# A change to a kernel

A Trainium2 kernel in raw Bass. Each change is traced through the code before it is run; then its result is given, and at the end why.

## The inputs

From the reference program:

~~~python
D_MODEL = 1024
BATCH = 1
SEQ = 1024
DEPTH = 2
N_EVEN = (DEPTH + 1) // 2
N_ODD = DEPTH // 2
MLA_HEADS = 8
MLA_NOPE = 64
MLA_ROPE = 32
MLA_V = 64
MLA_Q_RANK = 256
MLA_KV_RANK = 128
MLA_COLS = MLA_Q_RANK + MLA_KV_RANK + MLA_ROPE
MLA_SCALE = (MLA_NOPE + MLA_ROPE) ** -0.5
Q_BLOCK = 128
GDN_HEADS = 8
GDN_DK = 64
GDN_DV = 64
GDN_CONV = 4
GDN_CHUNK = 64
GDN_QKV = GDN_HEADS * (2 * GDN_DK + GDN_DV)
GDN_COLS = GDN_QKV + 2 * GDN_HEADS + GDN_HEADS * GDN_DV
HY_IN = MLA_COLS + GDN_COLS
HY_MIX = MLA_HEADS * MLA_V + GDN_HEADS * GDN_DV
RET_HEADS = 8
RET_DK = D_MODEL // RET_HEADS
RET_DV = 2 * D_MODEL // RET_HEADS
RET_CHUNK = 128
RET_IN = RET_HEADS * (2 * RET_DK + 2 * RET_DV)
RET_MIX = RET_HEADS * RET_DV
N_GROUPS = 4
EXPERTS_PER_GROUP = 8
N_EXPERTS = N_GROUPS * EXPERTS_PER_GROUP
TOP_K_IN_GROUP = 2
EXPERT_FF = 512
MOE_BLOCK = 128
ROPE_BASE = 10000.0
LN_EPS = 1e-5
RMS_EPS = 1e-6
DEEPNORM_ALPHA = (2.0 * DEPTH) ** 0.25
N_MOD = 6
~~~

The reference program's inputs, by name, type and shape:

~~~text
x: float32 [1, 1024, 1024]
c: float32 [1, 1024]
positions: int32 [1, 1024]
ada_w: float32 [2, 1024, 6144]
ada_b: float32 [2, 6144]
ln_mix_g: float32 [2, 1024]
ln_mix_b: float32 [2, 1024]
ln_ffn_g: float32 [2, 1024]
ln_ffn_b: float32 [2, 1024]
hy_w_in: float32 [1, 1024, 2480]
mla_q_norm: float32 [1, 256]
mla_w_uq: float32 [1, 256, 768]
mla_kv_norm: float32 [1, 128]
mla_w_ukv: float32 [1, 128, 1024]
gdn_conv_w: float32 [1, 4, 1536]
gdn_a_log: float32 [1, 8]
gdn_dt_bias: float32 [1, 8]
gdn_norm: float32 [1, 64]
hy_w_out: float32 [1, 1024, 1024]
ret_w_in: float32 [1, 1024, 6144]
ret_gn_g: float32 [1, 2048]
ret_gn_b: float32 [1, 2048]
ret_w_out: float32 [1, 2048, 1024]
moe_w_group: float32 [2, 1024, 4]
moe_b_group: float32 [2, 4]
moe_w_expert: float32 [2, 1024, 32]
moe_b_expert: float32 [2, 32]
moe_w_gate: float32 [2, 32, 1024, 512]
moe_w_up: float32 [2, 32, 1024, 512]
moe_w_down: float32 [2, 32, 512, 1024]
~~~

## The kernel

This version passes the check below. Parts that the changes do not touch are left out, as marked.

~~~python
import math
from contextlib import ExitStack
import numpy as np
import concourse.bass as bass
from concourse import mybir
from concourse.alu_op_type import AluOpType as ALU
P = 128
D = 1024
T = 1024
NT = T // P
KD = D // P
DEPTH = 2
NMOD = 6
# ... lines 14 to 17 left out
HEADS = 8
QR, KVR, ROPE, NOPE, VD = 256, 128, 32, 64, 64
QD = NOPE + ROPE
MLA_COLS = QR + KVR + ROPE
MLA_SCALE = QD ** -0.5
GD = 64
CONV = 4
QKV = HEADS * 3 * GD
CT = QKV // P
HY_IN = MLA_COLS + QKV + 2 * HEADS + HEADS * GD
RDK, RDV = 128, 256
RET_MIX = HEADS * RDV
NG, EPG = 4, 8
NE = NG * EPG
FF = 512
PAIRS = 2 * T
NBLK = PAIRS // P + NE
QUAD = 4
NFREQ = RDK // 2
# ... lines 37 to 42 stand in the diff
AX = mybir.AxisListType
class Chain:
    def __init__(self, eng, sem, base=0):
        self.eng, self.sem, self.base, self.n = eng, sem, base, 0
    def mark(self, ins):
        ins.then_inc(self.sem, 1)
        self.n += 1
    def do(self, ins):
        self.mark(ins)
        self.eng.wait_ge(self.sem, self.base + self.n)
class Program:
    def __init__(self, nc, io):
        self.nc, self.io = nc, io
        self.keep = ExitStack()
        self.stages, self.left, self.cleared = 0, [], []
    def sb(self, ctx, name, shape, dt=F32):
        return ctx.enter_context(self.nc.sbuf_tensor(name, shape, dt))
    def ps(self, ctx, name, shape, dt=F32):
        return ctx.enter_context(self.nc.psum_tensor(name, shape, dt))
    def sems(self, ctx, tag, *names):
        while self.cleared and self.cleared[0][0] < self.stages:
            for h in self.cleared.pop(0)[1]:
                self.nc.release_semaphore(h)
        got = [self.nc.alloc_semaphore(f"{tag}_{n}") for n in names]
        ctx.callback(self.left.extend, got)
        return got
# ... lines 69 to 81 left out
        return ctx.enter_context(self.nc.Block(no_gpsimd_drain=True))
# ... lines 83 to 85 left out
def constants(g, x, hw):
    nc, io = g.nc, g.io
    k = g.keep
    g.ident = g.sb(k, "ident", [P, P])
    g.ones = g.sb(k, "ones", [P, P])
    g.upto = g.sb(k, "upto", [P, P])
    g.before = g.sb(k, "before", [P, P])
    g.future = g.sb(k, "future", [P, P])
    g.futureT = g.sb(k, "futureT", [P, P])
    g.cos = g.sb(k, "cos", [P, NT, NFREQ])
    g.sin = g.sb(k, "sin", [P, NT, NFREQ])
    g.cols = g.sb(k, "cols", [P, P])
# ... lines 98 to 105 left out
    with ExitStack() as ctx:
        iota_i = g.sb(ctx, "iota_i", [P, P], I32)
        tok_i = g.sb(ctx, "tok_i", [P, NT], I32)
        counted, = g.sems(ctx, "c", "counted")
# ... lines 110 to 115 left out
        turn = g.sb(ctx, "turn", [P, NT, NFREQ])
# ... lines 117 to 119 left out
        pv = g.ps(ctx, "pv", [P, 512])
        pm = g.ps(ctx, "pm", [P, 512])
        (vec_in, pos_in, consts, posf, angs, rope_arg, ropes, turned, colsok, cactok, added, freqs, parts,
         weighed) = g.sems(
            ctx, "c", "vec_in", "pos_in", "consts", "posf", "angs", "rope_arg", "ropes", "turned", "colsok", "cactok",
            "added", "freqs", "parts", "weighed")
        w_in = g.sems(ctx, "c", *[f"w_in{i}" for i in range(FIRST * KD)])
        block = g.stage(ctx)
        @block.sync
        def _(sp):
            sp.dma_start(rows[NV:NV + KD, :], io["c"].rearrange("b (k p) -> (b k) p", p=P)).then_inc(vec_in, 16)
            sp.dma_start(rows[0:NV, :], io["ada_b"].rearrange("l (n p) -> (l n) p", p=P)).then_inc(vec_in, 16)
            sp.dma_start(rows[NV + KD:NV + KD + 2, :],
                         io["mla_q_norm"].rearrange("a (k p) -> (a k) p", p=P)).then_inc(vec_in, 16)
            sp.dma_start(rows[NV + KD + 2:NV + KD + 3, :], io["mla_kv_norm"]).then_inc(vec_in, 16)
            sp.dma_start(crow[:, :], io["gdn_conv_w"].rearrange("a j (m p) -> (a j m) p", p=P)).then_inc(vec_in, 16)
            for kk in range(KD):
                for v in range(FIRST):
                    sp.dma_start(wada[:, v, kk, :], ada_panel(io, v, kk)).then_inc(w_in[v * KD + kk], 16)
            for t in range(NT):
                sp.dma_start(g.xin[:, t, :], x[t * P:(t + 1) * P, :]).then_inc(g.x_in, 16)
            hw.loads(sp, io)
        @block.gpsimd
        def _(pool):
# ... lines 144 to 160 left out
            inv = 1.0 / (np.float32(10000.0) ** (np.arange(NFREQ, dtype=np.float32) / np.float32(NFREQ)))
            for i in range(NFREQ):
                pool.memset(freq[:, i:i + 1], float(inv[i])).then_inc(freqs, 1)
# ... lines 164 to 171 left out
        def _(pe):
            pe.wait_ge(consts, 9)
            pe.wait_ge(vec_in, 5 * 16)
            pe.transpose(pv[:, 0:NV + KD + 3], rows[0:NV + KD + 3, :], g.ident[0:NV + KD + 3, 0:NV + KD + 3])\
                .then_inc(turned, 1)
            pe.transpose(pv[:, P:P + CONV * CT], crow[:, :], g.ident[0:CONV * CT, 0:CONV * CT]).then_inc(turned, 1)
            pe.wait_ge(cactok, 1)
            for kk in range(KD):
                pe.wait_ge(w_in[kk], 16)
# ... lines 181 to 194 left out
        def _(dve):
            dve.wait_ge(turned, 2)
            dve.tensor_copy(g.cols[:, 0:NV + KD + 3], pv[:, 0:NV + KD + 3]).then_inc(colsok, 1)
            dve.tensor_copy(g.convw[:, :, :], pv[:, P:P + CONV * CT]).then_inc(colsok, 1)
# ... lines 199 to 218 left out
            for kk in range(KD):
                dve.wait_ge(w_in[KD + kk], 16)
# ... lines 221 to 234 left out
        def _(act):
            act.wait_ge(colsok, 1)
            act.activation(g.cact[:, :], g.cols[:, NV:NV + KD], ACT.Silu).then_inc(cactok, 1)
            for n, table in enumerate((g.sin, g.cos)):
                act.wait_ge(rope_arg, n + 1)
                act.activation(table[:, :, :], table[:, :, :], ACT.Sin).then_inc(ropes, 1)
    g.qnorm = g.cols[:, NV + KD:NV + KD + 2]
    g.kvnorm = g.cols[:, NV + KD + 2:NV + KD + 3]
class Turn:
    def __init__(self, g, ctx, tag, layer, which):
        self.g = g
        self.pt = [g.ps(ctx, f"{tag}_pt{i}", [P, 512]) for i in range(2)]
        self.turned, self.act_out, self.dve_out = g.sems(ctx, tag, "turned", "act_out", "dve_out")
        self.shift, self.scale = g.mod[:, layer, 3 * which, :], g.mod[:, layer, 3 * which + 1, :]
    def tensor(self, pe, t, z):
        for half, out in enumerate((self.act_out, self.dve_out)):
# ... lines 251 to 256 left out
    def scalar(self, act, t, out):
        act.wait_ge(self.turned, 2 * t + 1)
        for kk in range(4):
            ins = act.activation(out[:, kk, :], self.pt[0][:, kk * P:(kk + 1) * P], ACT.Identity,
                                 bias=self.shift[:, kk:kk + 1], scale=self.scale[:, kk:kk + 1])
# ... lines 262 to 272 left out
        block = g.stage(ctx)
        @block.tensor
        def _(pe):
            pe.wait_ge(g.x_in, 16 * NT)
            for t in range(NT):
                tiles[t % 2].tensor(pe, t // 2, g.xin[:, t, :])
        @block.scalar
        def _(act):
            for t in range(NT):
                tiles[t % 2].scalar(act, t // 2, g.columns(t))
        @block.vector
        def _(dve):
            for t in range(NT):
                tiles[t % 2].vector(dve, t // 2, g.columns(t))
# ... lines 287 to 290 left out
        sb = lambda name, shape: g.sb(ctx, "gd_" + name, shape)
# ... lines 292 to 302 left out
        self.w_in = g.sems(ctx, "gc", "w_in0", "w_in1")
        self.cols = g.io["hy_w_in"][0].rearrange("(k p) n -> p k n", p=P)[:, :, MLA_COLS:MLA_COLS + QKV]
    def load(self, sp, m):
        sp.dma_start(self.w[m % 2][:, :, :], self.cols[:, :, m * P:(m + 1) * P]).then_inc(self.w_in[m % 2], 16)
def gdn_convolve(g, o, d, cw):
    nc, io = g.nc, g.io
    H = HEADS
    NQK = 2 * H * GD // P
    with ExitStack() as ctx:
        w, w_in = cw.w, cw.w_in
# ... lines 313 to 332 left out
        block = g.stage(ctx)
        flat = lambda t: t[:, :, :].rearrange("p t h -> p (t h)")
        @block.sync
        def _(sp):
            sp.dma_start(dtb[:, :], io["gdn_dt_bias"].partition_broadcast(P)).then_inc(vec_in, 16)
            sp.dma_start(alog[:, :], io["gdn_a_log"].partition_broadcast(P)).then_inc(vec_in, 16)
            sp.dma_start(onorm[:, :], io["gdn_norm"].partition_broadcast(P)).then_inc(vec_in, 16)
            for m in range(2, CT):
                sp.wait_ge(proj, m - 1)
                cw.load(sp, m)
            sp.wait_ge(blanked, 1)
            for k in range(2):
                for u in range(2):
                    sp.dma_start(d.inv_dram[k][u], blank[:, :]).then_inc(cleared, 16)
            sp.wait_ge(rowsd, 1)
            sp.dma_start(d.rows_dram, rows[:, :]).then_inc(rows_out, 16)
            sp.wait_ge(rows_out, 16)
            sp.wait_ge(cleared, 64)
        @block.gpsimd
        def _(pool):
            pool.memset(eps[:, :], RMS_EPS)
            pool.memset(pair[:, :], 0.0).then_inc(made, 1)
            pool.wait_ge(made, 1)
            for i in range(2):
                pool.memset(pair[64 * i:64 * i + 64, 64 * i:64 * i + 64], 1.0).then_inc(made, 1)
                pool.wait_ge(made, 2 + i)
            pool.wait_ge(made, 3)
            pool.memset(blank[:, :], 0.0).then_inc(blanked, 1)
            pool.wait_ge(vec_in, 48)
            for t in range(NT):
                gt = o.gate[:, t, :].rearrange("p (h d) -> p h d", d=GD)
                pool.tensor_tensor(gt, gt, bc(onorm[:, :].unsqueeze(1), [P, H, GD]), ALU.mult).then_inc(gained, 1)
# ... lines 365 to 395 left out
        def _(dve):
# ... lines 397 to 437 left out
            def normal(m):
                dve.wait_ge(rnd, m + 1)
                dve.scalar_tensor_tensor(out=d.qkvT[:, m, :], in0=d.qkvT[:, m, :], scalar=GD ** -0.5 if m < NQK // 2 else 1.0,
                                         in1=rn[m % 2][:, :], op0=ALU.mult, op1=ALU.mult).then_inc(normed, 1)
# ... lines 442 to 490 left out
        self.w_in, self.gate_w_in = g.sems(ctx, "hi", "w_in", "gate_w_in")
# ... lines 492 to 498 left out
def hybrid_inputs(g, o, hw):
    nc, io = g.nc, g.io
# ... lines 501 to 503 left out
    with ExitStack() as ctx:
        wa, wg, w_in, gate_w_in = hw.wa, hw.wg, hw.w_in, hw.gate_w_in
# ... lines 506 to 508 left out
        latT = o.latT
# ... lines 510 to 525 left out
        modone, ffn_turned, ffn_kept, ffn_out, ffn_in = g.sems(
            ctx, "hi", "modone", "ffn_turned", "ffn_kept", "ffn_out", "ffn_in")
        ada_in = g.sems(ctx, "hi", *[f"ada_in{i}" for i in range(KD)])
        block = g.stage(ctx)
# ... lines 530 to 533 left out
        def _(sp):
            sp.dma_start(wq[:, :, :], io["mla_w_uq"][0].rearrange("(k p) n -> p k n", p=P)).then_inc(w2_in, 16)
            sp.dma_start(wv[:, :, :], io["mla_w_ukv"][0].rearrange("p (h n) -> p h n", h=HEADS)).then_inc(w2_in, 16)
            for v in range(FIRST, NVEC):
                for kk in range(KD):
                    if v > FIRST:
                        sp.wait_ge(added, (v - FIRST - 1) * KD + kk + 1)
                    sp.dma_start(o.mixT[:, kk, :], ada_panel(io, v, kk)).then_inc(ada_in[kk], 16)
# ... lines 542 to 548 left out
        STEPS = (NVEC - FIRST) * KD
# ... lines 550 to 553 left out
        def _(pe):
# ... lines 555 to 560 left out
            pe.wait_ge(w_in, 2 * 16)
# ... lines 562 to 596 left out
            for layer in range(DEPTH):
                at = (layer * NMOD + 3) * KD
# ... lines 599 to 604 left out
            for t in range(NT):
# ... lines 606 to 615 left out
                for c0, c1 in ((0, 480), (480, 768)):
                    at = 0 if c0 == 0 else 512
                    for kk in range(2):
                        mm = pe.matmul(pq[b][:, at:at + c1 - c0], latT[:, kk, t * P:(t + 1) * P], wq[:, kk, c0:c1],
                                       start=(kk == 0), stop=(kk == 1))
                mm.then_inc(qd, 1)
        @block.scalar
        def _(act):
# ... lines 624 to 626 left out
            for t in range(NT):
                act.wait_ge(copied, t + 1)
                for j, (a, b) in enumerate(((0, QR), (QR, QR + KVR))):
                    if j or t:
                        act.wait_ge(squared, 2 * t + j)
                    act.activation(junk[:, 0:b - a], lat[:, t, a:b], ACT.Square,
                                   accum_out=ss[:, t, j:j + 1]).then_inc(squared, 1)
# ... lines 634 to 636 left out
            act.activation(rs[:, :, :], rs[:, :, :], ACT.Exp, scale=-0.5).then_inc(rsd, 1)
            for n, (part, half) in enumerate(GROUPS):
                act.wait_ge(latTd, n + 1)
                gain = g.qnorm[:, part:part + 1] if part < 2 else g.kvnorm
                act.activation(latT[:, part, half * 512:(half + 1) * 512], pa[n % 2][:, :], ACT.Copy,
                               scale=gain).then_inc(latTok, 1)
            for half in range(2):
                act.wait_ge(krTd, half + 1)
                act.copy(o.krT[:, half * 512:(half + 1) * 512], pg[half][0:ROPE, :]).then_inc(krTok, 1)
            for t in range(NT):
                act.wait_ge(vd, t + 1)
                act.copy(o.v[:, t, :], pa[t % 2][:, :]).then_inc(vok, 1)
        @block.vector
        def _(dve):
            for t in range(NT):
                dve.wait_ge(proj, t + 1)
                dve.tensor_copy(lat[:, t, :], pa[t % 2][:, 0:NA]).then_inc(copied, 1)
                for n in range(t * PER, (t + 1) * PER):
                    v, kk = FIRST + n // KD, n % KD
                    dve.wait_ge(ada_in[kk], 16 * (v - FIRST + 1))
                    if kk == 0:
                        if v >= FIRST + 2:
                            dve.wait_ge(weighed, v - FIRST - 1)
                        dve.tensor_scalar(sums[v % 2], o.mixT[:, kk, :], g.cact[:, kk:kk + 1], None, ALU.mult)\
                            .then_inc(added, 1)
                    else:
                        dve.wait_ge(added, n)
                        dve.scalar_tensor_tensor(out=sums[v % 2], in0=o.mixT[:, kk, :],
# ... lines 665 to 667 left out
            dve.tensor_tensor(mod_flat[:, FIRST * KD:], pq[0][:, FIRST * KD:NVEC * KD], g.cols[:, FIRST * KD:NVEC * KD],
# ... lines 669 to 676 left out
            for j, n in enumerate((QR, KVR)):
# ... lines 678 to 690 left out
            for t in range(NT):
                for j, (a, b) in enumerate(((0, QR), (QR, QR + KVR))):
# ... lines 693 to 698 left out
            for t in range(NT):
                dve.wait_ge(qd, t + 1)
                for c0, heads in ((0, range(0, 5)), (512, range(5, 8))):
                    n = len(heads)
                    src = pq[t % 2][:, c0:c0 + n * QD].rearrange("p (h d) -> p h d", d=QD)
                    dst = o.q[:, t, heads[0]:heads[0] + n, :]
                    cos = bc(g.cos[:, t, 0:NFREQ:4].unsqueeze(1), [P, n, HR])
                    sin = bc(g.sin[:, t, 0:NFREQ:4].unsqueeze(1), [P, n, HR])
                    last = Chain(dve, qrope, ch.n)
                    rope(last, dst[:, :, NOPE:NOPE + HR], dst[:, :, NOPE + HR:QD], src[:, :, NOPE:NOPE + HR],
                         src[:, :, NOPE + HR:QD], cos, sin, qt[0][:, 0:n, :], qt[1][:, 0:n, :])
                    ch.n += last.n
                    ch.do(dve.tensor_copy(dst[:, :, 0:NOPE], src[:, :, 0:NOPE]))
# ... lines 712 to 860 stand in the diff
    W = H * GD
    with ExitStack() as ctx:
        sb = lambda name, shape, dt=F32: g.sb(ctx, "dr_" + name, shape, dt)
        ring = lambda name, n, shape: [sb(f"{name}{i}", shape) for i in range(n)]
        unit = sb("unit", [64, B, B])
        dec = ring("dec", 2, [P, H, C])
        eh = ring("eh", 2, [P, H // 2, C])
        LT, AT = ring("LT", 3, [P, H, C]), ring("AT", 3, [P, H, C])
        kdec, v = ring("kdec", 4, [P, H, GD]), ring("v", 3, [P, H, GD])
        U, X, XT = ring("U", 2, [64, B, B]), ring("X", 2, [64, B, B]), ring("XT", 2, [64, B, B])
        outer = sb("outer", [64, 64])
# ... lines 872 to 880 left out
        bank = [g.ps(ctx, f"dr_b{i}", [P, 512]) for i in range(8)]
        names = ("masks units zeroed diffd decayd hexp turnk turnv kdecd vd ltm ltd atm atd solved turnedx lms "
                 "qgd kgd pmm pmd tw wt tsub ssub low12 s12d kgm xd qgm txm vnd om kvm std osq ossum ossd ori orsd yd yT "
                 "mixd step blank").split()
        S = dict(zip(names, g.sems(ctx, "dr", *names)))
        grow_in, h_in, low_out, u_in, inv_out, inv_in = (
            g.sems(ctx, "dr", f"{n}0", f"{n}1") for n in ("grow_in", "h_in", "low_out", "u_in", "inv_out", "inv_in"))
        block = g.stage(ctx)
# ... lines 889 to 891 left out
        tok = lambda c: slice(c * C, (c + 1) * C)
        grow = d.rows_dram.rearrange("(c h) t -> c h t", h=H)
        growh = d.rows_dram.rearrange("(c m i) t -> c i m t", m=H // 2, i=2)
        def part(h):
            return slice(64 * (h % 2), 64 * (h % 2) + 64)
# ... lines 897 to 899 left out
        def blocks(n, b, k):
            at = B * (k % 4)
            return d.inv_dram[n][b][B * k:B * k + B, :].rearrange("j (h c) -> h j c", c=64)[:, :, at:at + B]
        @block.sync
        def _(sp):
# ... lines 905 to 915 left out
            def low_parts(c):
# ... lines 917 to 920 left out
                for k in range(8):
                    at = B * k
                    sp.dma_start(d.low_dram[b].rearrange("(k h) (j t) -> k j h t", h=H, t=B)[k],
                                 LT[c % 3][B * k:B * k + B, :, at:at + B]).then_inc(low_out[b], 16)
# ... lines 925 to 930 left out
            def inverse_out(c):
# ... lines 932 to 935 left out
                for k in range(8):
                    sp.dma_start(blocks(0, b, k), X[b][H * k:H * k + H, :, :]).then_inc(inv_out[b], 16)
# ... lines 938 to 963 left out
        def _(pool):
# ... lines 965 to 970 left out
            def solve(c):
# ... lines 972 to 975 left out
                pool.tensor_copy(X[b][:, :, :], unit[:, :, :]).then_inc(S["units"], 1)
# ... lines 977 to 989 left out
                pool.tensor_copy(XT[b][:, :, :], X[b][:, :, :].rearrange("p j t -> p t j")).then_inc(S["turnedx"], 1)
                pool.wait_ge(S["turnedx"], c + 1)
            def joins(c):
                pool.wait_ge(S["blank"], 4)
                pool.wait_ge(S["ltd"], 2 * c + 2)
                for k in range(2):
# ... lines 996 to 998 left out
                    for at in range(0, P, 2 * n):
                        to = at % 64 + n
                        if at:
                            pool.wait_ge(S["lms"], 6 * c + 4 * k + at // (2 * n))
# ... lines 1003 to 1021 left out
        def _(pe):
# ... lines 1023 to 1030 left out
            def first_products(l, k):
# ... lines 1032 to 1037 left out
                quarters(bank[0], LM[k][l % 2], Td[l % 2]).then_inc(S["pmm"], 1)
            def second_products(l, k):
# ... lines 1040 to 1044 left out
                quarters(bank[0], Sd[l % 2], Pm).then_inc(S["tw"], 1)
                quarters(bank[2], Pm, Sd[l % 2]).then_inc(S["wt"], 1)
# ... lines 1047 to 1083 left out
            def solved_values(r):
                wait("xd", 2 * r + 2)
                wait("s12d", r + 1)
                for h in range(H):
                    for i in range(2):
                        q = slice(64 * i, 64 * i + 64)
                        mm = pe.matmul(bank[7][q, h * GD:(h + 1) * GD], SF[r % 2][:, h, q], x[:, h, :], start=True, stop=True,
                                       skip_group_check=True)
                mm.then_inc(S["txm"], 1)
            def scores(b, src, done):
                if src:
                    wait("kdecd", b)
                    wait("vd", b)
                else:
                    wait("ltd", 2 * b + 2)
                for h in range(H):
                    mm = pe.matmul(bank[4 + h % 2][:, h // 2 * C:(h // 2 + 1) * C], d.qkvT[part(h), 4 + h // 2, tok(b)],
                                   d.qkvT[part(h), src + h // 2, tok(b)], start=True, stop=True)
                mm.then_inc(S[done], 1)
# ... lines 1103 to 1157 left out
        def _(act):
# ... lines 1159 to 1163 left out
            def values(b):
                wait("turnv", b + 1)
                if b >= 3:
                    wait("xd", 2 * (b - 2))
                act.copy(f8(v[b % 3]), bank[5][:, :]).then_inc(S["vd"], 1)
# ... lines 1169 to 1336 left out
        self.mixT = g.sb(ctx, "mixT0", [P, KD, T])
# ... lines 1338 to 1340 left out
        self.latT = g.sb(ctx, "latT", [P, 3, T])
        self.krT = g.sb(ctx, "krT", [ROPE, T])
        self.v = g.sb(ctx, "mla_v", [P, NT, HEADS * VD])
        self.q = g.sb(ctx, "mla_q", [P, NT, HEADS, QD])
class ResidualNorm:
    def __init__(self, g, ctx, tag, x_dram, out_dram, layer, gate, gain, bias, NX, NZ, turn):
        self.NX, self.NZ, self.turn = NX, NZ, turn
# ... lines 1348 to 1350 left out
        sb = lambda name, shape: g.sb(ctx, f"{tag}_{name}", shape)
# ... lines 1352 to 1362 left out
        self.S = dict(zip(names, g.sems(ctx, tag, *names)))
# ... lines 1364 to 1393 left out
        for half in range(2):
# ... lines 1395 to 1410 left out
        S, z = self.S, self.z[t % self.NZ]
# ... lines 1412 to 1422 left out
        for half in range(2):
# ... lines 1424 to 1429 left out
        S, r = self.S, self.rstd[:, t:t + 1]
# ... lines 1431 to 1436 left out
        S, z = self.S, self.z[t % self.NZ]
# ... lines 1438 to 1441 left out
    def scalar(self, act):
        S = self.S
        for t in range(NT):
# ... lines 1445 to 1448 left out
            act.activation(z[:, :], z[:, :], ACT.Identity, bias=self.nmr[:, t:t + 1],
                           scale=self.rstd[:, t:t + 1]).then_inc(S["normed"], 1)
# ... lines 1451 to 1456 left out
        S, z = self.S, self.z[t % self.NZ]
# ... lines 1458 to 1461 left out
class Router:
    N = NG + NE
    def __init__(self, g, ctx, tag, layer):
        self.g, self.io, self.layer = g, g.io, layer
        right = lambda name, shape: ctx.enter_context(g.nc.sbuf_tensor(f"{tag}_{name}", shape, F32, side="right"))
        self.w, self.bias = right("w", [P, KD, self.N]), right("bias", [P, self.N])
        self.L = right("L", [P, NT, self.N])
        self.w_in, self.b_in, self.sums, self.copied, self.back, self.done = g.sems(
            ctx, tag, "w_in", "b_in", "sums", "copied", "back", "done")
    def loads(self, sp):
        io, layer = self.io, self.layer
# ... lines 1473 to 1479 left out
    def sum_tiles(self, pe, bank, first, last, turn):
# ... lines 1481 to 1484 left out
        cols = slice(first * P, last * P)
# ... lines 1486 to 1488 left out
    def copy_tiles(self, act, n, out, bank, first, last):
        cols = slice(first * P, last * P)
# ... lines 1491 to 1503 left out
def mix_out(g, tag, mixT, nk, w, x_dram, out_dram, layer, router):
    nc, io = g.nc, g.io
    with ExitStack() as ctx:
        turn = Turn(g, ctx, f"{tag}t", layer, 1)
# ... lines 1508 to 1510 left out
        py = [g.ps(ctx, f"{tag}_py{i}", [P, D]) for i in range(3)]
        logit_rows = rn.diag[0:router.N, :, :].rearrange("n k p -> n (k p)")
        proj, = g.sems(ctx, tag, "proj")
        w_in = g.sems(ctx, tag, *[f"w_in{i}" for i in range(nk // 4)])
        block = g.stage(ctx)
# ... lines 1516 to 1518 left out
        def _(sp):
            for c in range(nk // 4):
                sp.dma_start(ws[:, 4 * c:4 * c + 4, :], wr[:, 4 * c:4 * c + 4, :]).then_inc(w_in[c], 16)
            router.loads(sp)
            rn.traffic(sp)
# ... lines 1524 to 1551 left out
        def _(dve):
            rn.gate_diag(dve)
            rn.vector(dve, proj, py)
            router.add_bias(dve, py[0])
        @block.scalar
        def _(act):
            rn.gate_copy(act, py[2])
            rn.scalar(act)
            router.copy_tiles(act, 1, logit_rows, early, 0, 4)
            router.copy_tiles(act, 2, logit_rows, early, 4, NT - 2)
            rn.turn.scalar(act, NT - 1, g.columns(NT - 1))
            router.copy_tiles(act, 4, logit_rows, late, NT - 2, NT)
        @block.gpsimd
        def _(pool):
            for t in range(NT):
                rn.pool(pool, t)
class RetentionWeights:
    def __init__(self, g, ctx):
        self.w = [ctx.enter_context(g.nc.sbuf_tensor(f"ret_w{u}", [P, KD, 2 * RDK + 2 * RDV], F32, side="right"))
                  for u in range(2)]
        self.w_in = g.sems(ctx, "ret", "w_in0", "w_in1")
        w_dram = g.io["ret_w_in"][0].rearrange("(k p) n -> p k n", p=P)
        self.parts = []
        at = off = 0
        for width in (RDK, RDK, RDV, RDV):
            cols = w_dram[:, :, at:at + HEADS * width].rearrange("p k (h n) -> p k h n", n=width)
# ... lines 1578 to 1581 left out
        for off, width, cols in self.parts:
# ... lines 1583 to 1586 left out
def retention(g, mixT, rw):
    nc, io = g.nc, g.io
    STEPS = HEADS * NT
# ... lines 1590 to 1593 left out
    with ExitStack() as ctx:
        sb = lambda name, shape, dt=F32: g.sb(ctx, f"ret_{name}", shape, dt)
        w, w_in = rw.w, rw.w_in
        gain = sb("gain", [P, HEADS, RDV])
        bias = sb("bias", [P, HEADS, RDV])
# ... lines 1599 to 1609 left out
        scores = [sb(f"scores{i}", [P, P]) for i in range(2)]
# ... lines 1611 to 1623 left out
        S = dict(zip(names, g.sems(ctx, "ret", *names)))
        block = g.stage(ctx)
        before = lambda s: max(s, 0)
        after = lambda s: s + 1
        @block.sync
        def _(sp):
            for h in range(2, HEADS):
                sp.wait_ge(S["gates"], (h - 1) * NT)
                rw.load(sp, h)
# ... lines 1633 to 1649 left out
        def _(pe):
# ... lines 1651 to 1666 left out
            def turn(s):
                pe.wait_ge(S["roped"], 6 * s + 6)
                pe.wait_ge(S["turnc"], before(s))
                for i in range(2):
                    mm = pe.transpose(p_turn[:, i * P:(i + 1) * P], qkr[s % 4][:, i, :], g.ident[:, :])
                mm.then_inc(S["turned"], 1)
# ... lines 1673 to 1763 left out
            dve.tensor_scalar(decay[:, 0, :], decay[:, 0, :], RDK ** -0.5, None, ALU.mult).then_inc(S["exps"], 1)
# ... lines 1765 to 1821 left out
def route(g, tag, r, layer, ew, L, x_dram):
    nc, io = g.nc, g.io
    BIG = 99.0
    NH = 4
    with ExitStack() as ctx:
        sb = lambda name, shape, dt=F32: g.sb(ctx, f"{tag}_{name}", shape, dt)
# ... lines 1828 to 1842 left out
        nb, cum, zero, more = (sb(n, [P, NE]) for n in "nb cum zero more".split())
# ... lines 1844 to 1849 left out
        B = sb("B", [P, 2, NT, NBLK])
# ... lines 1851 to 1862 left out
        S = dict(zip(names, g.sems(ctx, tag, *names)))
        block = g.stage(ctx)
        @block.sync
        def _(sp):
            ew.first_loads(sp)
        @block.gpsimd
        def _(pool):
            pool.memset(zero[:, :], 0.0).then_inc(S["zeroed"], 1)
            pool.memset(C[:, :, 0], 0.0).then_inc(S["zeroed"], 1)
            pool.memset(later[:, :, :], 1.0).then_inc(S["zeroed"], 1)
            pool.wait_ge(S["zeroed"], 3)
            pool.memset(later[:, :, 0:1], 0.0).then_inc(S["zeroed"], 1)
            pool.memset(tokf[:, :], float(4 * PAIRS)).then_inc(S["zeroed"], 1)
            pool.tensor_scalar(slot0[:, :], iota[:, 0:NE], float(P), float(P * (NE - 1)), ALU.mult, ALU.subtract)                .then_inc(S["zeroed"], 1)
            pool.wait_ge(S["blanked"], 2)
            pool.wait_ge(S["tokens"], 1)
            for b in range(2):
                pool.indirect_dma_start(out=r.xg[b][:, :], out_offset=None, in_=x_dram,
                                        in_offset=bass.IndirectOffsetOnAxis(ap=r.token[:, b:b + 1], axis=0),
                                        bounds_check=T - 1, oob_is_err=False).then_inc(r.x_in[b], 16)
# ... lines 1883 to 1907 left out
        def _(act):
            act.wait_ge(S["grp"], 1)
            act.activation(t4[:, :, :], t4[:, :, :], ACT.Exp).then_inc(S["gexp"], 1)
            act.wait_ge(S["diff"], 1)
            act.activation(ex[:, :], ex[:, :], ACT.Exp).then_inc(S["dexp"], 1)
            for b in range(2):
                act.activation(r.xg[b][:, :], bc(g.ones[:, 0:1], [P, D]), ACT.Copy, scale=0.0).then_inc(S["blanked"], 1)
            for kk in range(KD):
                ins = act.activation(diag[:, kk, :], g.ident[:, :], ACT.Copy, scale=g.mod[:, layer, 5, kk:kk + 1])
            ins.then_inc(S["diagd"], 1)
            act.wait_ge(S["gated"], 1)
            act.copy(r.gate[:, :], pgate[:, :]).then_inc(S["gatec"], 1)
# ... lines 1920 to 2014 left out
        io = g.io
        self.g, self.ctx, self.tag = g, ctx, tag
# ... lines 2017 to 2039 left out
    nc, io = g.nc, g.io
# ... lines 2041 to 2044 left out
    shift, scale = g.ffn_mod[:, layer, 0, :], g.ffn_mod[:, layer, 1, :]
    ew.last_slot()
    with ExitStack() as ctx:
        sb = lambda name, shape, dt=F32: g.sb(ctx, f"{tag}_{name}", shape, dt)
# ... lines 2049 to 2061 left out
        S = dict(zip(names, g.sems(ctx, tag, *names)))
        pairs = {n: g.sems(ctx, tag, n + "0", n + "1") for n in "idxd didxd stored".split()}
        pairs["x_in"] = r.x_in
        block = g.stage(ctx)
# ... lines 2066 to 2141 left out
            def turn(m, u):
                k, b = turns(m, u, 0)
                pe.wait_ge(pairs["x_in"][b], k * 16 + 16)
                for half in range(2):
                    reach(pe, S["xd" if half else "xa"], m * QUAD + u)
                    for j in range(4):
                        kk = 4 * half + j
                        mm = pe.transpose(px[half][:, j * P:(j + 1) * P], xg[b][:, kk:D:KD], g.ident[:, :])
                    mm.then_inc(S["xt_b"] if half else S["xt_a"], 1)
# ... lines 2151 to 2298 left out
def combine(g, tag, r, y_dram, x_dram, out_dram, layer, ahead=None):
    nc, io = g.nc, g.io
    NR, NB = 4, 3
    with ExitStack() as ctx:
        sb = lambda name, shape: g.sb(ctx, f"{tag}_{name}", shape)
# ... lines 2304 to 2311 left out
        py = [g.ps(ctx, f"{tag}_py{i}", [P, D]) for i in range(NB)]
        turn = Turn(g, ctx, f"{tag}t", layer + 1, 0) if ahead else None
        names = "vec_in weighed summed stat moments rooted rstdd nmrd normed gained done".split()
        S = dict(zip(names, g.sems(ctx, tag, *names)))
        r_in = g.sems(ctx, tag, *[f"r_in{b}" for b in range(NR)])
        stored = g.sems(ctx, tag, *[f"stored{b}" for b in range(NR)])
        block = g.stage(ctx)
        @block.sync
        def _(sp):
            for t in range(NT):
                if t >= NR:
                    sp.wait_ge(S["summed"], t - NR + 1)
                for k in range(2):
                    sp.dma_start(rows[k][t % NR][:, :], y_dram[k * T + t * P:k * T + (t + 1) * P, :])\
                        .then_inc(r_in[t % NR], 16)
                sp.dma_start(x[t % NR][:, :], x_dram[t * P:(t + 1) * P, :]).then_inc(r_in[t % NR], 16)
                if t == 1:
                    sp.dma_start(gain_b[:, :], io["ln_ffn_g"][layer].partition_broadcast(P)).then_inc(S["vec_in"], 16)
                    sp.dma_start(bias_b[:, :], io["ln_ffn_b"][layer].partition_broadcast(P)).then_inc(S["vec_in"], 16)
            if ahead:
                ahead.first_loads(sp)
# ... lines 2333 to 2386 left out
        def _(act):
            for n in range(NT + 3):
                if n < NT:
                    act.wait_ge(S["moments"], 2 * n + 2)
                    act.activation(rstd[:, n:n + 1], rstd[:, n:n + 1], ACT.Sqrt).then_inc(S["rooted"], 1)
                if 1 <= n <= NT:
                    t = n - 1
                    act.wait_ge(S["nmrd"], t + 1)
                    if t >= NR:
                        act.wait_ge(stored[t % NR], 16 * (t // NR))
                        if turn:
                            act.wait_ge(turn.turned, 2 * (t - NR + 1))
                    act.activation(z[t % NR][:, :], py[t % NB][:, :], ACT.Identity, bias=nmr[:, t:t + 1],
                                   scale=rstd[:, t:t + 1]).then_inc(S["normed"], 1)
                if turn and n >= 3:
                    turn.scalar(act, n - 3, g.columns(n - 3))
        @block.gpsimd
        def _(pool):
            pool.wait_ge(S["vec_in"], 32)
            for t in range(NT):
                pool.wait_ge(S["gained"], t + 1)
                pool.tensor_tensor(z[t % NR][:, :], z[t % NR][:, :], bias_b[:, :], ALU.add).then_inc(S["done"], 1)
                pool.wait_ge(S["done"], t + 1)
                pool.dma_start(out_dram[t * P:(t + 1) * P, :], z[t % NR][:, :]).then_inc(stored[t % NR], 16)
            for b in range(NR):
                pool.wait_ge(stored[b], 16 * (NT // NR))
def moe(g, tag, x_dram, out_dram, layer, turned, router, following=None):
# ... lines 2414 to 2483 left out
    arrays, io = {}, {}
# ... lines 2485 to 2487 left out
        io[name] = nc.dram_tensor(f"in_{name}_dram", a.shape, _mybir.dt.from_np(a.dtype), kind="ExternalInput").ap()
# ... lines 2489 to 2492 left out
~~~

## The check

Each version is built for the chip and then run in the instruction-level simulator with its race detector on. The run must end, and the outputs must be finite and agree with the reference within bounds. A version can fail by a data race, a semaphore race, a deadlock, NaN or inf, wrong values, a read of memory that it has not written, or a refusal by the build. The simulator fills memory that was never written with NaN and refuses most reads of bytes that still belong to an earlier tile.

## Change 1, to the kernel above

~~~diff
--- before.py
+++ after.py
@@ -37,6 +37,7 @@
 NVEC = DEPTH * NMOD
 FIRST = 2
 F32 = mybir.dt.float32
+BF16 = mybir.dt.bfloat16
 I32 = mybir.dt.int32
 U32 = mybir.dt.uint32
 ACT = mybir.ActivationFunctionType
@@ -712,149 +713,193 @@
 def attention(g, o, cw):
     nc, io = g.nc, g.io
     NB = T // P
-    ITEMS = [(u, i) for u in range(2) for i in range(NB)]
-    HALVES = [(n, b) for n, (u, i) in enumerate(ITEMS) for b in range(i // 4 + 1)]
-    NI, NH = len(ITEMS), len(HALVES)
-    upto_item = [sum(1 for m, _ in HALVES if m <= n) for n in range(NI)]
+    PAIR = HEADS // 2
+    ORDER = (7, 0, 6, 1, 5, 2, 4, 3)
+    ITEMS = [(m, i, u) for m in range(PAIR) for i in ORDER for u in range(2)]
+    NI = len(ITEMS)
+    STEPS = NI // 2
+    PIECES = 6
+    halves = [ITEMS[n][1] // 4 + 1 for n in range(NI)]
+    halves_before = [sum(halves[:n]) for n in range(NI + 1)]
     with ExitStack() as ctx:
-        wk_all = g.sb(ctx, "at_wk_all", [P, HEADS, NOPE])
-        wk = [g.sb(ctx, f"at_wk{u}", [P, NOPE]) for u in range(2)]
-        qs = [g.sb(ctx, f"at_qs{u}", [P, NT, QD]) for u in range(2)]
-        qT = [g.sb(ctx, f"at_qT{u}", [QD, T]) for u in range(2)]
-        kT = [g.sb(ctx, f"at_kT{u}", [QD, T]) for u in range(2)]
+        wk = g.sb(ctx, "at_wk", [P, HEADS, NOPE])
+        mask16 = g.sb(ctx, "at_mask16", [P, P], BF16)
+        ident16 = g.sb(ctx, "at_ident16", [P, P], BF16)
+        qT = [[g.sb(ctx, f"at_qT{b}{u}", [QD, T]) for u in range(2)] for b in range(2)]
+        kT = [[g.sb(ctx, f"at_kT{b}{u}", [QD, T]) for u in range(2)] for b in range(2)]
         p = [g.sb(ctx, f"at_p{u}", [P, T]) for u in range(2)]
         pT = [g.sb(ctx, f"at_pT{u}", [P, NB, P]) for u in range(2)]
-        otok = g.sb(ctx, "at_o", [P, NT, 2 * VD])
         nmax = g.sb(ctx, "at_nmax", [P, NI])
         tot = g.sb(ctx, "at_tot", [P, NI])
         inv = g.sb(ctx, "at_inv", [P, NI])
         sc = [g.ps(ctx, f"at_s{u}", [P, T]) for u in range(2)]
         pt = [g.ps(ctx, f"at_pt{u}", [P, 512]) for u in range(2)]
-        po = [g.ps(ctx, f"at_po{u}", [P, 512]) for u in range(2)]
-        (w_in, krok, staged, kd, qd, kok, qok, scored, maxed, probs, turned, pTok, pv, topd, invd, normed, oTd, oTok) = g.sems(
-            ctx, "at", "w_in", "krok", "staged", "kd", "qd", "kok", "qok", "scored", "maxed", "probs", "turned", "pTok",
-            "pv", "topd", "invd", "normed", "oTd", "oTok")
+        po = g.ps(ctx, "at_po", [P, 4, P])
+        kq = g.ps(ctx, "at_kq", [P, 512])
+        (w_in, krok, prepd, kept, qfirst, scored, maxed, probs, turned, pTok, pv, invd, normed, mixd) = g.sems(
+            ctx, "at", "w_in", "krok", "prepd", "kept", "qfirst", "scored", "maxed", "probs", "turned", "pTok",
+            "pv", "invd", "normed", "mixd")
         block = g.stage(ctx)
-        PAIR = HEADS // 2
+        first_banks = [sc[0][:, 0:512], sc[0][:, 512:T], sc[1][:, 0:512], sc[1][:, 512:T], kq[:, :], pt[0][:, :]]
+        def piece_bank(m, j):
+            return first_banks[j] if m == 0 else kq[:, :]
+        def query_piece(j):
+            return (j - 2) // 2, (j - 2) % 2
+        def piece_of(s):
+            m, j = s // (STEPS // PAIR) + 1, s % (STEPS // PAIR)
+            return (m, j) if m < PAIR and j < PIECES else None
         @block.sync
         def _(sp):
-            sp.dma_start(wk_all[:, :, :], io["mla_w_ukv"][0].rearrange("p (h n) -> p h n", h=HEADS)[:, :, 0:NOPE])\
+            sp.dma_start(wk[:, :, :], io["mla_w_ukv"][0].rearrange("p (h n) -> p h n", h=HEADS)[:, :, 0:NOPE])\
                 .then_inc(w_in, 16)
             for m in range(2):
                 cw.load(sp, m)
-        @block.gpsimd
-        def _(pool):
-            pool.wait_ge(w_in, 16)
-            with pool.Fori(0, PAIR) as m:
-                for u in range(2):
-                    pool.wait_ge(kd, m * 2)
-                    pool.wait_ge(qd, m * 2)
-                    qp = o.q[:, :, :, :].rearrange("p t (m u) d -> p t m u d", u=2)
-                    wp = wk_all[:, :, :].rearrange("p (m u) d -> p m u d", u=2)
-                    pool.tensor_copy(qs[u][:, :, :], qp[:, :, bass.ds(m, 1), u, :].rearrange("p t a d -> p t (a d)"))\
-                        .then_inc(staged, 1)
-                    pool.tensor_copy(wk[u][:, :], wp[:, bass.ds(m, 1), u, :].rearrange("p a d -> p (a d)"))\
-                        .then_inc(staged, 1)
         @block.tensor
         def _(pe):
-            def scores(m, n):
-                u, i = ITEMS[n]
-                s = sc[n % 2]
-                pe.wait_ge(probs, m * NI + max(n - 1, 0))
-                end = (i + 1) * P
+            def piece(m, j):
+                bank = piece_bank(m, j)
+                if m:
+                    pe.wait_ge(kept, max((m - 1) * PIECES + 2 + j, 2))
+                if j < 2:
+                    mm = pe.matmul(bank, wk[:, 2 * m:2 * m + 2, :], o.latT[:, 2, j * 512:(j + 1) * 512], start=True, stop=True)
+                else:
+                    u, half = query_piece(j)
+                    for t in range(4):
+                        mm = pe.transpose(bank[0:QD, t * P:(t + 1) * P], o.q[:, 4 * half + t, 2 * m + u, :], g.ident[:, :])
+                mm.then_inc(prepd, 1)
+            def scores(n):
+                m, i, u = ITEMS[n]
+                s, end = sc[n % 2], (i + 1) * P
+                if n >= 2:
+                    pe.wait_ge(probs, n - 1)
+                if n % (2 * NB) == 0:
+                    if m == 0:
+                        pe.wait_ge(qfirst, 4)
+                        pe.wait_ge(kept, 2)
+                        pe.wait_ge(krok, 6)
+                    else:
+                        pe.wait_ge(kept, 2 + m * PIECES)
                 for c0 in range(0, end, 512):
                     c1 = min(c0 + 512, end)
-                    pe.matmul(s[:, c0:c1], qT[u][:, i * P:end], kT[u][:, c0:c1], start=True, stop=(c1 < end))
-                pe.matmul(s[:, i * P:end], g.ident[:, :], g.futureT[:, :], start=False, stop=True).then_inc(scored, 1)
-            def values(m, n):
-                u, i = ITEMS[n]
-                for b in range(i // 4 + 1):
-                    h = HALVES.index((n, b))
-                    pe.wait_ge(probs, m * NI + n + 1)
-                    pe.wait_ge(pTok, m * NH + max(h - 1, 0))
+                    pe.matmul(s[:, c0:c1], qT[m % 2][u][:, i * P:end], kT[m % 2][u][:, c0:c1], start=True, stop=(c1 < end))
+                pe.matmul(s[:, i * P:end], ident16[:, :], mask16[:, :], start=False, stop=True).then_inc(scored, 1)
+            def turn(n):
+                i = ITEMS[n][1]
+                pe.wait_ge(normed, n + 1)
+                for b in range(halves[n]):
+                    h = halves_before[n] + b
+                    if h >= 2:
+                        pe.wait_ge(pTok, h - 1)
                     for j in range(4 * b, min(4 * b + 4, i + 1)):
                         mm = pe.transpose(pt[h % 2][:, (j - 4 * b) * P:(j - 4 * b + 1) * P],
                                           p[n % 2][:, j * P:(j + 1) * P], g.ident[:, :])
                     mm.then_inc(turned, 1)
-                if n + 2 < NI:
-                    scores(m, n + 2)
-                pe.wait_ge(normed, m * NI + max(n - 1, 0))
-                pe.wait_ge(pTok, m * NH + upto_item[n])
+            def values(s):
+                m, i, _ = ITEMS[2 * s]
+                pe.wait_ge(pTok, halves_before[2 * s + 2])
+                if s >= 4:
+                    pe.wait_ge(mixd, s - 3)
                 for j in range(i + 1):
-                    mm = pe.matmul(po[n % 2][:, 0:VD], pT[n % 2][:, j, :], o.v[:, j, bass.ds(m * (2 * VD) + u * VD, VD)],
-                                   start=(j == 0), stop=(j == i))
+                    for u in range(2):
+                        h = 2 * m + u
+                        mm = pe.matmul(po[u * VD:(u + 1) * VD, s % 4, :], o.v[:, j, h * VD:(h + 1) * VD], pT[u][:, j, :],
+                                       start=(j == 0), stop=(j == i), skip_group_check=True)
                 mm.then_inc(pv, 1)
-            pe.wait_ge(krok, 2)
-            with pe.Fori(0, PAIR) as m:
-                for u in range(2):
-                    pe.wait_ge(staged, m * 4 + (2 * u + 2))
-                    pe.wait_ge(probs, m * NI)
-                    pe.wait_ge(oTok, m)
-                    pe.wait_ge(kok, m * 2 + u)
-                    for c in range(2):
-                        mm = pe.matmul(sc[0][0:NOPE, c * 512:(c + 1) * 512], wk[u][:, :],
-                                       o.latT[:, 2, c * 512:(c + 1) * 512], start=True, stop=True)
-                    mm.then_inc(kd, 1)
-                    pe.wait_ge(qok, m * 2 + u)
-                    for t in range(NT):
-                        mm = pe.transpose(sc[1][0:QD, t * P:(t + 1) * P], qs[u][:, t, :], g.ident[:, :])
-                    mm.then_inc(qd, 1)
-                pe.wait_ge(kok, m * 2 + 2)
-                pe.wait_ge(qok, m * 2 + 2)
-                scores(m, 0)
-                scores(m, 1)
-                for n in range(NI):
-                    values(m, n)
-                pe.wait_ge(normed, m * NI + NI)
-                for t in range(NT):
-                    mm = pe.transpose(sc[0][:, t * P:(t + 1) * P], otok[:, t, :], g.ident[:, :])
-                mm.then_inc(oTd, 1)
+            pe.wait_ge(w_in, 16)
+            for j in range(PIECES):
+                piece(0, j)
+            scores(0)
+            scores(1)
+            for s in range(STEPS):
+                for n in (2 * s, 2 * s + 1):
+                    turn(n)
+                    if n + 2 < NI:
+                        scores(n + 2)
+                if piece_of(s):
+                    piece(*piece_of(s))
+                values(s)
         @block.scalar
         def _(act):
-            for u in range(2):
-                act.copy(kT[u][NOPE:QD, :], o.krT[:, :]).then_inc(krok, 1)
-            with act.Fori(0, PAIR) as m:
+            def keep(m, j):
+                bank = piece_bank(m, j)
+                act.wait_ge(prepd, m * PIECES + j + 1)
+                if j < 2:
+                    cols = slice(j * 512, (j + 1) * 512)
+                    act.copy(kT[m % 2][0][0:NOPE, cols], bank[0:NOPE, :])
+                    act.copy(kT[m % 2][1][0:NOPE, cols], bank[NOPE:2 * NOPE, :]).then_inc(kept, 1)
+                else:
+                    u, half = query_piece(j)
+                    act.activation(qT[m % 2][u][:, half * 512:(half + 1) * 512], bank[0:QD, :], ACT.Copy, scale=MLA_SCALE)\
+                        .then_inc(kept, 1)
+            def exps(n):
+                i = ITEMS[n][1]
+                act.wait_ge(maxed, n + 1)
+                if n >= 2:
+                    act.wait_ge(turned, halves_before[n - 1])
+                act.activation(p[n % 2][:, 0:(i + 1) * P], sc[n % 2][:, 0:(i + 1) * P], ACT.Exp,
+                               bias=nmax[:, n:n + 1], scale=1.0, accum_out=tot[:, n:n + 1]).then_inc(probs, 1)
+            def out(s):
+                m, i, _ = ITEMS[2 * s]
+                act.wait_ge(pv, s + 1)
+                act.copy(o.mixT[:, m, i * P:(i + 1) * P], po[:, s % 4, :]).then_inc(mixd, 1)
+            act.copy(mask16[:, :], g.futureT[:, :]).then_inc(krok, 1)
+            act.copy(ident16[:, :], g.ident[:, :]).then_inc(krok, 1)
+            for b in range(2):
                 for u in range(2):
-                    act.wait_ge(kd, m * 2 + (u + 1))
-                    act.copy(kT[u][0:NOPE, :], sc[0][0:NOPE, :]).then_inc(kok, 1)
-                for n, (u, i) in enumerate(ITEMS):
-                    act.wait_ge(maxed, m * NI + n + 1)
-                    act.wait_ge(turned, m * NH + (upto_item[n - 2] if n >= 2 else 0))
-                    act.activation(p[n % 2][:, 0:(i + 1) * P], sc[n % 2][:, 0:(i + 1) * P], ACT.Exp,
-                                   bias=nmax[:, n:n + 1], scale=MLA_SCALE, accum_out=tot[:, n:n + 1]).then_inc(probs, 1)
-                act.wait_ge(oTd, m + 1)
-                act.copy(o.mixT[:, bass.ds(m, 1), :].rearrange("p a t -> p (a t)"), sc[0][:, :]).then_inc(oTok, 1)
+                    act.copy(kT[b][u][NOPE:QD, :], o.krT[:, :]).then_inc(krok, 1)
+            for j in range(2):
+                keep(0, j)
+            exps(0)
+            exps(1)
+            for s in range(STEPS):
+                for n in (2 * s + 2, 2 * s + 3):
+                    if n < NI:
+                        exps(n)
+                if piece_of(s):
+                    keep(*piece_of(s))
+                out(s)
         @block.vector
         def _(dve):
-            def top(m, n):
-                u, i = ITEMS[n]
-                dve.wait_ge(scored, m * NI + n + 1)
-                dve.tensor_reduce(tot[:, n:n + 1], sc[n % 2][:, 0:(i + 1) * P], AX.X, ALU.max).then_inc(topd, 1)
-                dve.wait_ge(topd, m * NI + n + 1)
-                dve.tensor_scalar(nmax[:, n:n + 1], tot[:, n:n + 1], -MLA_SCALE, None, ALU.mult).then_inc(maxed, 1)
-            with dve.Fori(0, PAIR) as m:
-                for u in range(2):
-                    dve.wait_ge(qd, m * 2 + (u + 1))
-                    dve.tensor_copy(qT[u][:, :], sc[1][0:QD, :]).then_inc(qok, 1)
-                top(m, 0)
-                top(m, 1)
-                for n, (u, i) in enumerate(ITEMS):
-                    for b in range(i // 4 + 1):
-                        h = HALVES.index((n, b))
-                        nb = min(4, i + 1 - 4 * b)
-                        dve.wait_ge(turned, m * NH + h + 1)
-                        dve.wait_ge(pv, m * NI + max(n - 1, 0))
-                        dve.tensor_copy(pT[n % 2][:, 4 * b:4 * b + nb, :].rearrange("p j q -> p (j q)"),
-                                        pt[h % 2][:, 0:nb * P]).then_inc(pTok, 1)
-                    if n + 2 < NI:
-                        top(m, n + 2)
-                    dve.wait_ge(probs, m * NI + n + 1)
-                    dve.reciprocal(inv[:, n:n + 1], tot[:, n:n + 1]).then_inc(invd, 1)
-                    dve.wait_ge(invd, m * NI + n + 1)
-                    dve.wait_ge(pv, m * NI + n + 1)
-                    dve.wait_ge(oTd, m)
-                    dve.tensor_scalar(otok[:, i, u * VD:(u + 1) * VD], po[n % 2][:, 0:VD], inv[:, n:n + 1], None,
-                                      ALU.mult).then_inc(normed, 1)
+            def top(n):
+                i = ITEMS[n][1]
+                dve.wait_ge(scored, n + 1)
+                dve.tensor_reduce(nmax[:, n:n + 1], sc[n % 2][:, 0:(i + 1) * P], AX.X, ALU.max, negate=True).then_inc(maxed, 1)
+            def normal(n):
+                i = ITEMS[n][1]
+                dve.wait_ge(probs, n + 1)
+                dve.reciprocal(inv[:, n:n + 1], tot[:, n:n + 1]).then_inc(invd, 1)
+                dve.wait_ge(invd, n + 1)
+                dve.tensor_scalar(p[n % 2][:, 0:(i + 1) * P], p[n % 2][:, 0:(i + 1) * P], inv[:, n:n + 1], None, ALU.mult)\
+                    .then_inc(normed, 1)
+            def turned_copy(n, b):
+                i = ITEMS[n][1]
+                h, nb = halves_before[n] + b, min(4, i + 1 - 4 * b)
+                dve.wait_ge(turned, h + 1)
+                if n >= 2:
+                    dve.wait_ge(pv, n // 2)
+                dve.tensor_copy(pT[n % 2][:, 4 * b:4 * b + nb, :].rearrange("p j q -> p (j q)"), pt[h % 2][:, 0:nb * P])\
+                    .then_inc(pTok, 1)
+            for j in range(2, PIECES):
+                u, half = query_piece(j)
+                dve.wait_ge(prepd, j + 1)
+                dve.tensor_scalar(qT[0][u][:, half * 512:(half + 1) * 512], piece_bank(0, j)[0:QD, :], MLA_SCALE, None, ALU.mult)\
+                    .then_inc(qfirst, 1)
+            top(0)
+            top(1)
+            normal(0)
+            for s in range(STEPS):
+                a, b = 2 * s, 2 * s + 1
+                turned_copy(a, 0)
+                normal(b)
+                for half in range(1, halves[a]):
+                    turned_copy(a, half)
+                if a + 2 < NI:
+                    top(a + 2)
+                for half in range(halves[b]):
+                    turned_copy(b, half)
+                if a + 2 < NI:
+                    normal(a + 2)
+                    top(b + 2)
 def delta_rule(g, o, d):
     nc = g.nc
     H, C, B = HEADS, P, 16
~~~

### Trace

1. The diff in order.
   - `BF16` is added.
   - `ITEMS` becomes 64 entries `(m, i, u)`, with 32 steps of two items and `PIECES = 6`.
   - SBUF: `qs`, `otok` and the small `wk` go. `mask16` and `ident16` come, and `qT` and `kT` become 2x2.
   - PSUM: `sc` 2x[P,1024], `pt` 2x[P,512], `po` [P,4,P], `kq` [P,512].
   - Semaphores: 14 replace 18. The three `Fori` loops go.
   - PE gains `piece`, `scores`, `turn` and `values`.
   - ACT gains `keep`, `exps` and `out`.
   - DVE gains the first q pieces, `top`, `normal` and `turned_copy`.
   - The gpsimd block goes, together with the `staged` waits.

2. Space. PSUM takes 4 banks for `sc`, 2 for `pt`, 1 for `po` (4*128*4 = 2048 B) and 1 for `kq`: 8 exactly. SBUF gains 16384 B of `qT`/`kT`, 512 B of bf16 tiles and 576 B of columns. It loses 6144 + 4096 + 512 B. The net is +6720 B; the total cannot be formed from the printed lines.

3. Operands.
   - `wk[:, 2 * m:2 * m + 2, :]` gives 128 stationary columns, `latT` 512 moving columns, and the output is one bank.
   - The mask matmul has both operands bf16 and an fp32 destination.
   - `ident16` and `mask16` are copied by ACT before the four `krT` copies. 2 + 4 = 6 matches `wait_ge(krok, 6)`.
   - `bank[NOPE:2 * NOPE]` starts at partition 64 and covers 64.
   - `po[u * VD:...]` starts at 0 or 64, whole quadrants.
   - The mask's value is in left-out lines. Only a value that bf16 turns into infinity would matter.

4. First pieces. For m=0, pieces 0,1 use the halves of `sc[0]`, 2,3 those of `sc[1]`, 4 uses `kq` and 5 `pt[0]`. ACT drains 0,1 (`kept` = 2) and DVE drains 2..5 (`qfirst` = 4). Could `scores(0)` overwrite an undrained bank? It waits for `qfirst` 4, `kept` 2 and `krok` 6, so `sc[0]`, `sc[1]`, `kq` and `pt[0]` are all free. PE order carries this to `scores(1)`, `turn(0)` and `piece(1, 0)`.

5. Later pieces. `piece(1,0)` waits for `kept` max(2,2)=2, `piece(1,1)` for 3 and `piece(2,0)` for 8. After `keep(1,5)` the count is 8, so `kq` is never rewritten early. `scores(16)`, issued in step 7, waits for 2+6 = 8. `keep(1,5)` sits in ACT step 5, earlier. For m=3, `scores(48)` waits for 20, and `kept` ends at 20. Is `qT[0]` rewritten for m=2 while m=0 scores read it? `piece(2,0)` is issued in step 8, after scores up to 19. The m=0 scores end at 15. The Trainium skill's TensorE page says matmuls complete in program order, so `prepd` covers those reads.

6. Score ring. `scores(n)` waits for `probs` n-1, which is `exps(n-2)` finished. That ACT read follows `maxed`, hence the DVE reduce. `exps(n)` writes `p[n%2]` after `turned` reaches `halves_before[n-1]`, so the transposes of item n-2 are done, and these followed `normed`. For n=2, `halves_before[1]` = 2, the two halves of i=7. Closed. `negate=True` puts -max in `nmax`. With q already scaled, `scale=1.0` gives the same exponent. `tot` is written by the accumulator before `reciprocal` waits for `probs`.

7. `pt` and `pT`. Half h waits for `pTok` h-1, so h-2 has been copied. `turned_copy(n)` waits for `pv` n//2: for n=2, 1, so `values(0)` has released `pT[0]`. `values(0)` waits for `halves_before[2]` = 4. Items 2,3 have i=0, one half each, so `values(1)` waits for 6. Last step: s=31 waits for all halves, 16 items per m giving (2+1+2+1+2+1+2+1)*2 = 24, hence 96. DVE increments 96 times.

8. Deadlock. Step 0: DVE runs `top(0)`, `top(1)`, `normal(0)`, and PE `turn(0)` makes `turned` 2. DVE copies half 0 and runs `normal(1)`, which needs `probs` 2, already issued. It then copies half 1, and `top(2)` needs `scored` 3; PE issues `scores(2)` right after `turn(0)`. `turn(1)` needs `normed` 2 and `pTok` 1,2, all earlier in DVE order. `normal(2)` needs `exps(2)`, which needs `maxed` 3 and `turned` 2. `top(3)` needs `scores(3)`, after `turn(1)`. PE then does `piece(1,0)` and `values(0)`. ACT waits for `prepd` 7 and `pv` 1 after `exps(3)`. Middle step 8: `scores(18)` and `scores(19)` wait for `probs` 17 and 18, whose exps were issued in ACT steps 7 and 7. No cycle. In step 31 the guards drop items past 63.

9. `po`. The slot is s%4, and `values(4)` waits for `mixd` 1, so the same bytes are safe. Yet all four slots share one bank. Does anything put `out(s-1)` before `values(s)`? `values(s)` depends on `exps(2s+1)`, which ACT issues before `out(s-1)`; only `out(s-2)` is ordered. The Trainium skill's PSUM page says a TensorE write beside a ScalarE read of one bank and quadrant collides even at other columns. In time, however, `values(s)` also needs `normal(2s+1)`, its transposes and its PSUM copies. `out(s-1)` follows `exps(2s+1)` with at most one `keep`, whose piece was issued in step s-1. So the read normally finishes well before the write. By bytes there is no overlap; by bank the order is unenforced.

10. Written bits in `po`. `start=True` clears both quadrants of a half for the whole bank, but not data. Slot s-1's group is finished by then, and u=0 and u=1 lie in different quadrants, so interleaving them over j loses nothing. The output row u*64+d in chunk m matches the old transposed `otok`, and every `i` of `ORDER` is stored once.

11. Weighing. Values, counts and buffer reuse close. The riskiest new access is the ACT read in `out` beside the next PE write in the single `po` bank. Bytes are closed by `pe.wait_ge(mixd, s - 3)`. The bank conflict is kept off only by the long dependency chain through `normed` and `pTok`. Smaller doubts are the unprinted SBUF total and mask value. The forecast is a pass, with a bank conflict as the main alternative.

Verdict before the run: it passes the check (chance of passing: 69 in 100).

### Result

The version failed with a data race.

~~~text
PsumBankConflict: PSUM bank conflict (core 0): PE WRITE(at_po) and the earlier Activation READ(at_po) both use PSUM bank 6, partitions 0-31, and nothing orders them: the earlier instruction is Activation instruction #94 and engine PE is only synchronized with Activation instructions through #93.
Prior Instruction I-2823 : ACT TensorCopy wait:S[at_pv]>=1 out=[dt.float32@mixT0_set+896:[[8192, 128], [1, 128]]] in=[dt.float32@at_po_set:[[512, 128], [1, 128]]]  update:S[at_mixd]++1
Current Instruction I-1772 :  PE Matmult wait:S[at_pTok]>=6 out=[dt.float32@at_po_set+128:[[512, 64], [1, 128]]] in=[dt.float32@at_pT0_set:[[1024, 128], [1, 128]], dt.float32@mla_v_set:[[4096, 128], [1, 64]]] start_tensor_calc=True stop_tensor_calc=True tile_size=(128, 64) tile_position=(0, 0) 
~~~

## Trying a fix

Step 9 found this fault. I-2823 is `out(0)` reading slot 0 of `at_po` and adding to `mixd`. I-1772 is `values(1)` writing at +128 in bank 6, after `pTok` 6 only. Each `values(s)` must wait for `mixd` s, because every slot shares that bank.

~~~diff
--- before.py
+++ after.py
@@ -798,6 +798,6 @@
                 m, i, _ = ITEMS[2 * s]
                 pe.wait_ge(pTok, halves_before[2 * s + 2])
-                if s >= 4:
-                    pe.wait_ge(mixd, s - 3)
+                if s:
+                    pe.wait_ge(mixd, s)
                 for j in range(i + 1):
                     for u in range(2):
~~~

`mixd` s means `out(s-1)` has finished, so the bank has no pending read, and the old byte wait is covered. The new risk is a deadlock, but `out(s-1)` needs only `pv` s, the exps through 2s+1 and a `keep` whose piece belongs to step s-1, all issued before `values(s)`. `kq`, `sc` and `pt` are already guarded per bank. Wrong values from the unprinted mask or the written bits remain possible. Chance of passing: 88 in 100.

The patched version passed the check.

The passing run confirms that the new wait closes the reported conflict and brings no deadlock; mask and written bits pass too. The patched version was not run on a chip. The patch is a cure: from `values(1)` on, PE waits for the previous `out`. It gives up any overlap of `values(s)` with `out(s-1)`, so the four slots no longer let `values` run ahead of `out`.

## Why change 1 failed

The rule is the one on the Trainium skill's PSUM page: guard by bank and quadrant, not by address. Before the change there were two `po` tiles, one bank each, and PE waited for `normed` of the item two back before reusing one.

A chip would be harmed whenever the two accesses overlap: that page measured `PSUM_COLLISION` and wrong reads for this pair of engines, even at disjoint columns.

The trace in hindsight. Step 9 reached the fault and let it go. It relied on "the read normally finishes well before the write". That is a guess about duration; no increment or wait stands behind it. The chain through `normed` and `pTok` returns to ACT only at `exps(2s+1)`. For s=1, `scores(5)` needs `probs` 4, and `piece(1, 1)` needs `kept` 3, that is `keep(1, 0)`, which ACT issues directly before `out(0)`. Neither covers that read, so the missing order is certain at the first reuse of the bank.

Step 11 repeats the guess where it says that the conflict "is kept off only by the long dependency chain". It then ranked the conflict as the alternative to a pass, although the stated check includes a race detector. The patched version turns the guess into a wait.

Step 1 also miscounts: four `Fori` loops go (gpsimd, tensor, scalar, vector), not three.

To carry over. When a change packs several ring slots into one PSUM bank, check that any two accesses by different engines to the same bank and quadrant are ordered, whichever slots they touch. A long dependency chain counts only if it passes through the earlier access's own increment or a later one of its engine.
